# A change to a kernel

A Trainium2 kernel in raw Bass. Each change is traced through the code before it is run; then its result is given, and at the end why.

## The inputs

From the reference program:

~~~python
D_MODEL = 2048
BATCH = 1
SEQ = 256
DEPTH = 1
RMS_EPS = 1e-6
ATTN_HEADS = 16
ATTN_HEAD_DIM = 128
Q_LORA = 512
KV_LORA = 256
IDX_HEADS = 16
IDX_DIM = 64
INDEX_TOPK = 256
Q_BLOCK = 128
SSM_EXPAND = 2
SSM_INNER = SSM_EXPAND * D_MODEL
SSM_HEAD_DIM = 64
SSM_HEADS = SSM_INNER // SSM_HEAD_DIM
SSM_GROUPS = 8
SSM_HEADS_PER_GROUP = SSM_HEADS // SSM_GROUPS
SSM_STATE = 128
SSM_CONV = 4
SSM_CONV_DIM = SSM_INNER + 2 * SSM_GROUPS * SSM_STATE
SSM_CHUNK = 256
PEER_HEADS = 8
PEER_NKEYS = 128
PEER_EXPERTS = PEER_NKEYS * PEER_NKEYS
PEER_KEY_DIM = 128
PEER_TOPK = 16
PEER_BLOCK = 128
IN_WIDTHS = (Q_LORA, KV_LORA, IDX_DIM, IDX_HEADS, SSM_INNER, SSM_CONV_DIM, SSM_HEADS, D_MODEL, D_MODEL)
IN_WIDTH = sum(IN_WIDTHS)
IN_OFFSETS = tuple(int(o) for o in np.cumsum(IN_WIDTHS)[:-1])
kernel_name = "hybrid_dsa_mamba2_peer_block"
_drawn_inputs = setup_inputs
def setup_inputs(seed: int = 0) -> dict:
    key = jax.random.key(seed)
    ks = jax.random.split(key, 26)
    L = DEPTH
    f32 = jnp.float32
    def nrm(k, shape, fan_in):
        return jax.random.normal(k, shape, f32) * (fan_in ** -0.5)
    def gain(k, n):
        return 1.0 + 0.02 * jax.random.normal(k, (L, n), f32)
    dt0 = jnp.exp(jax.random.uniform(ks[13], (L, SSM_HEADS), f32, minval=float(np.log(1e-3)), maxval=float(np.log(1e-1))))
    return {
        "x": jax.random.normal(ks[0], (BATCH, SEQ, D_MODEL), f32),
        "g_norm1": gain(ks[1], D_MODEL),
        "w_in": nrm(ks[2], (L, D_MODEL, IN_WIDTH), D_MODEL),
        "g_cq": gain(ks[3], Q_LORA),
        "g_ckv": gain(ks[4], KV_LORA),
        "w_uq": nrm(ks[5], (L, Q_LORA, ATTN_HEADS * ATTN_HEAD_DIM), Q_LORA),
        "w_ukv": nrm(ks[6], (L, KV_LORA, ATTN_HEADS * 2 * ATTN_HEAD_DIM), KV_LORA),
        "g_qn": gain(ks[7], ATTN_HEAD_DIM),
        "g_kn": gain(ks[8], ATTN_HEAD_DIM),
        "w_iq": nrm(ks[9], (L, Q_LORA, IDX_HEADS * IDX_DIM), Q_LORA),
        "w_o_attn": nrm(ks[10], (L, ATTN_HEADS * ATTN_HEAD_DIM, D_MODEL), ATTN_HEADS * ATTN_HEAD_DIM),
        "conv_w": nrm(ks[11], (L, SSM_CONV, SSM_CONV_DIM), SSM_CONV),
        "conv_b": 0.02 * jax.random.normal(ks[12], (L, SSM_CONV_DIM), f32),
        "dt_bias": dt0 + jnp.log(-jnp.expm1(-dt0)),
        "a_log": jnp.log(jax.random.uniform(ks[14], (L, SSM_HEADS), f32, minval=1.0, maxval=16.0)),
        "d_skip": 1.0 + 0.1 * jax.random.normal(ks[15], (L, SSM_HEADS), f32),
        "g_ssm": gain(ks[16], SSM_INNER),
        "w_o_ssm": nrm(ks[17], (L, SSM_INNER, D_MODEL), SSM_INNER),
        "w_out": nrm(ks[18], (L, D_MODEL, D_MODEL), D_MODEL),
        "g_norm2": gain(ks[19], D_MODEL),
        "w_peer_q": nrm(ks[20], (L, D_MODEL, PEER_HEADS * 2 * PEER_KEY_DIM), D_MODEL),
        "peer_keys": nrm(ks[21], (L, PEER_HEADS, 2, PEER_NKEYS, PEER_KEY_DIM), PEER_KEY_DIM),
        "peer_u": nrm(ks[22], (L, PEER_EXPERTS, D_MODEL), D_MODEL),
        "peer_v": nrm(ks[23], (L, PEER_EXPERTS, D_MODEL), PEER_HEADS),
    }
def setup_inputs(seed=0):
    import zlib
    import numpy as np
    out = dict(_drawn_inputs(seed))
    spreads = {}
    factors = {'g_cq': 3.142,
     'g_ckv': 5.605,
     'g_qn': 6.281,
     'g_kn': 7.519,
     'g_ssm': 16.726,
     'conv_b': 3.958,
     'g_norm2': 7.468}
    for name, (base, spread) in spreads.items():
        noise = np.random.default_rng([zlib.crc32(name.encode()), seed]).standard_normal(out[name].shape)
        drawn = base * np.exp(spread * noise) if base else spread * noise
        out[name] = __import__('jax').numpy.asarray(drawn.astype(out[name].dtype))
    for name, factor in factors.items():
        out[name] = (out[name] * factor).astype(out[name].dtype)
    return out
~~~

## The kernel

This version passes the check below. Parts that the changes do not touch are left out, as marked.

~~~python
from contextlib import ExitStack
import concourse.bass as bass
from concourse import mybir
ALU = mybir.AluOpType
ACT = mybir.ActivationFunctionType
AX = mybir.AxisListType
F32 = mybir.dt.float32
F32R = mybir.dt.float32r
I32 = mybir.dt.int32
BF16 = mybir.dt.bfloat16
U32 = mybir.dt.uint32
P = 128
BANK = 512
PIECE_KC = 2
RING = 4
AHEAD = RING - 1
# ... lines 17 to 27 stand in the diff
EPS = 1e-6
RSQRT_MAGIC = float(0x5F3759DF)
class Steps:
    def __init__(self, eng, sem):
        self.eng, self.sem, self.n, self.offset = eng, sem, 0, 0
    def mark(self, instruction):
        instruction.then_inc(self.sem, 1)
        self.n += 1
        return self.n
    def wait(self, n=None):
        self.eng.wait_ge(self.sem, self.offset + (self.n if n is None else n))
    def wait_apart(self, passed):
        self.wait()
        self.eng.sem_inc(passed, 1)
    def enter(self, index, per_trip, first=0):
        self.n -= first * per_trip
        self.start, self.per = self.n, per_trip
        self.offset, self.first = index * per_trip, first
# ... lines 46 to 48 left out
def hybrid_block(nc, x, g_norm1, w_in, g_cq, g_ckv, w_uq, w_ukv, g_qn, g_kn, w_iq, w_o_attn,
                 conv_w, conv_b, dt_bias, a_log, d_skip, g_ssm, w_o_ssm, w_out,
                 g_norm2, w_peer_q, peer_keys, peer_u, peer_v, out):
    T, D = x.shape[1], x.shape[2]
    NT = T // P
    KC = D // P
# ... lines 55 to 68 left out
    TAPS = conv_w.shape[1]
    PH = peer_keys.shape[1]
    NK = peer_keys.shape[3]
    PK = 16
# ... lines 73 to 102 left out
    top = [(nc.sbuf_base + 63) // 64 * 64]
    most = [0]
    def sb(name, shape, dtype=F32):
        size = 4
        for s in shape[1:]:
            size *= s
        t = nc.alloc_sbuf_tensor_at(name, shape, dtype, offset=top[0])
        top[0] += (size + 31) // 32 * 32
        most[0] = max(most[0], top[0])
        return t
# ... lines 113 to 141 left out
    r_after_bc = top[0]
# ... lines 143 to 167 left out
    top[0] = r_qi
# ... lines 169 to 171 left out
    top[0] = r_attn_end
# ... lines 173 to 175 left out
    top[0] = r_after_bc
# ... lines 177 to 181 left out
    top[0] = r_attn_end
# ... lines 183 to 187 left out
    top[0] = r_after_bc
# ... lines 189 to 209 left out
    UNITS = NT * PH
    top[0] = r_after_y
    x1 = sb("x1", [P, NT, D])
    r_keys = top[0]
    keys = sb("keys", [P, 2 * PH, P])
    top[0] = r_keys
# ... lines 216 to 218 left out
    top[0] = r_bc
    gain2 = sb("gain2", [P, D])
    sq2 = sb("sq2", [P, NT, BANK])
    top[0] -= 4 * NT * BANK
    qp = sb("qp", [P, 2, 4, T])
# ... lines 224 to 229 stand in the diff
    top_f = sb("top_f", [P, 2, 2, PK])
    pair_i = sb("pair_i", [P, 2, PK], U32)
    pair_hl = sb("pair_hl", [P, 2, 2, PK], U32)
    pair_f = sb("pair_f", [P, 2, 2, PK])
    block_ident = sb("block_ident", [P, GROUP])
# ... lines 235 to 239 left out
    eid = sb("eid", [P, UNITS, PK], U32)
# ... lines 241 to 245 left out
    gate_m = sb("gate_m", [P, UNITS, PK])
    iota_k = sb("iota_k", [P, NK])
    iota_ki = sb("iota_ki", [P, NK], I32)
    assert top[0] <= r_after_y
# ... lines 250 to 258 stand in the diff
    dense_raw = sb("dense_raw", [P, 2, D])
    top[0] = r_after_bc
    x1_back = sb("x1_back", [P, NT, D])
    top[0] = r_dense
    hot = sb("hot", [P, HOT_RING, HOT, NK])
    top[0] = r_keys + NT * D * 4
    r_keys_t = top[0]
    u_t = sb("u_t", [P, 2, TURN * P])
    dot_junk = sb("dot_junk", [P, D], BF16)
    top[0] = r_keys_t
    hot_gate = sb("hot_gate", [P, 2, CHUNK, DENSE])
    top[0] = r_late
    pick_hl = sb("pick_hl", [P, 2, UNITS * PK], U32)
    pick_hlf = sb("pick_hlf", [P, 2, UNITS * PK])
# ... lines 273 to 279 stand in the diff
    top[0] = r_ident_end
    cand = sb("cand", [P, 2, PK, PK])
    pick = sb("pick", [P, 2, PK, PK])
    assert top[0] <= r_consts
    top[0] = r_act
    u_slots = sb("u_slots", [P, U_RING, D])
# ... lines 286 to 291 left out
    with ExitStack() as ctx:
        def sem(name):
            return ctx.enter_context(nc.semaphore(name))
        acc = [ctx.enter_context(nc.psum_tensor(f"acc{i}", [P, 2, BANK], F32)) for i in "AB"]
        A, B = acc
        small = ctx.enter_context(nc.psum_tensor("small", [P, 2, BANK], F32))
        pair_d = ctx.enter_context(nc.psum_tensor("pair_d", [P, 2, BANK], F32))
# ... lines 299 to 312 left out
        pool_step = sem("pool_step")
# ... lines 314 to 360 left out
        unit_ids = sem("unit_ids")
# ... lines 362 to 367 left out
        v_ids = sem("v_ids")
# ... lines 369 to 372 left out
        merged = sem("merged")
# ... lines 374 to 378 left out
        iota_ready = sem("iota_ready")
# ... lines 380 to 382 left out
        ut_copied = sem("ut_copied")
        ut_used = sem("ut_used")
        d_taken = sem("d_taken")
        picks_ready = sem("picks_ready")
        picks_turned = sem("picks_turned")
# ... lines 388 to 393 stand in the diff
        U_turn_x = 1
        S0_dve = 1 + 8
# ... lines 396 to 420 left out
        X1_AT = (4, 5)
        SCORES_AT = 0
# ... lines 423 to 428 stand in the diff
        def v_ring(n):
            return n if n < V_IN_U else n - U_RING
        def v_groups(n):
            return n // 4 + 1 if n < V_PAIRS else V_PAIRS // 4 + (n - V_PAIRS) // 2 + 1
        def v_freed(r):
            return v_groups(r if r < V_IN_U else r + U_RING)
        def v_slot(n):
            if V_IN_U <= n < V_IN_U + U_RING:
                return u_slots[:, n - V_IN_U, :]
            return v_slots[:, v_ring(n) % V_RING, :]
        def v_landing(n):
            if V_IN_U <= n < V_IN_U + U_RING:
                return u_landed[n - V_IN_U], (PK * UNITS // U_RING + 1) * 16
            return v_landed[v_ring(n) % V_RING], (v_ring(n) // V_RING + 1) * 16
# ... lines 443 to 452 stand in the diff
                    + sum(m % RING == k % RING and m <= k for m in gates))
        class At:
# ... lines 455 to 477 left out
        def _(sp):
# ... lines 479 to 507 left out
            for i, v in enumerate((dt_bias, a_log, d_skip)):
                sp.dma_start(steps_bc[:, i, :], v[0:1, :].broadcast_to([P, SH])).then_inc(steps_landed, 16)
# ... lines 510 to 547 left out
            for i in range(DENSE):
                if i >= 2:
                    sp.wait_ge(ut_full, U_TURNS * (i - 1))
                dense_block(peer_u, i)
            sp.wait_ge(ut_used, U_TURNS * DENSE)
# ... lines 553 to 555 left out
            sp.wait_ge(hot_used, CHUNKS * HOTS)
# ... lines 557 to 568 left out
        def _(pool):
            steps = Steps(pool, pool_step)
            def select(t, pattern, base, channel, fill):
                steps.wait()
# ... lines 573 to 581 left out
            steps.wait()
# ... lines 583 to 592 left out
            steps.wait()
# ... lines 594 to 611 left out
            steps.wait()
# ... lines 613 to 617 left out
            with pool.Fori(0, SG) as g:
                pool.wait_ge(small_free_dve, g * G_DVE + sf_dve_g)
                pool.dma_start(cum_row[:, :, :].rearrange("p h t -> p (h t)"),
                               cum_dram[bass.ds(g, 1), :].broadcast_to([P, GH * T])).then_inc(cum_landed, 16)
# ... lines 622 to 624 left out
                pool.tensor_copy(gain_g[:, :], columns[:, bass.ds(g * 4 + (5 * CC + KC), 4)]).then_inc(group_ready, 1)
# ... lines 626 to 636 left out
            for d in range(4):
# ... lines 638 to 640 left out
                steps.wait()
# ... lines 642 to 647 left out
            pool.dma_start(gain2[:, :], g_norm2[0:1, :].broadcast_to([P, D])).then_inc(late_landed[2], 16)
            def gather_u(u, k):
                n = PK * u + k
                if n >= U_RING:
                    pool.wait_ge(u_free, n - U_RING + 1)
                    pool.sem_inc(pool_passed, 1)
# ... lines 654 to 656 left out
            def gather_v(n):
# ... lines 658 to 665 left out
                if V_IN_U <= n < V_IN_U + U_RING:
                    pool.wait_ge(u_free, PK * UNITS - U_RING + n - V_IN_U + 1)
                    pool.sem_inc(pool_passed, 1)
                elif n >= V_RING:
                    pool.wait_ge(v_free, v_freed(v_ring(n) - V_RING))
                    pool.sem_inc(pool_passed, 1)
                pool.indirect_dma_start(v_slot(n), None, peer_v[0],
                                        bass.IndirectOffsetOnAxis(ap=v_eid[:, u, m // 4, m % 4:m % 4 + 1], axis=0),
                                        bounds_check=FIRST_DENSE - 1, oob_is_err=False).then_inc(v_landing(n)[0], 16)
            pool.wait_ge(w_used, n_pq)
            steps.mark(pool.memset(v_slots[:, (r_conv - r_v) // (4 * D), 0:(r_bc - r_conv) // 4], 0.0))
# ... lines 677 to 683 stand in the diff
                gather_u(n // PK, n % PK)
            for n in range(PK):
                if n in FIRST_V_AT:
                    v = FIRST_V_AT.index(n)
                    if v == 0:
# ... lines 689 to 707 stand in the diff
            def split(at):
                slot = at.k % RING
# ... lines 710 to 713 left out
                act.activation(w_hi[:, slot, :, 0:w], w_raw[:, slot, :, 0:w], ACT.Copy).then_inc(hi_split, 1)
# ... lines 715 to 719 left out
            def turn_hi(u, bank, dst, gain, first):
                full(u)
                for i in range(2):
                    ins = act.activation(dst[:, first + i, :], small[:, bank, i * T:(i + 1) * T], ACT.Copy,
                                         scale=1.0 if gain is None else gain[:, first + i:first + i + 1])
# ... lines 725 to 740 left out
            act.activation(x_junk2[:, :], x_sb[:, 1, :], ACT.Square, accum_out=ss[:, 1:2]).then_inc(x_squared, 1)
            act.wait_ge(x_rstd, 1)
            act.activation(x_sb[:, 1, :], x_sb[:, 1, :], ACT.Copy, scale=rstd[:, 1:2]).then_inc(xn_ready, 1)
# ... lines 744 to 759 left out
            for n in range(2 * KP + 4):
# ... lines 761 to 782 left out
                if n in (n_idx + 1, n_idx + 3):
                    b = (n - n_idx) // 2
                    done(act, At(n))
                    act.activation(qi_hi[:, 4 * b:4 * b + 4, :].rearrange("p c t -> p (c t)"),
                                   (A, pair_d)[b][:, :, :].rearrange("p b n -> p (b n)"),
                                   ACT.Copy).then_inc(acc_free_act, 1)
                if n == n_idx + 2:
                    turn_hi(U_first + 2, U_first % 2, ckvt_hi, columns[:, c_cqg + 4:c_cqg + 6], 0)
            for h in range(IDXH):
# ... lines 792 to 794 left out
                act.activation(relu[:, h % 2].rearrange("p t s -> p (t s)"), small[:, (U_idx + h) % 2, :],
                               ACT.Relu).then_inc(small_free_act, 1)
                if h == 13:
                    act.wait_ge(da_ready, 1)
                    act.activation(da_split[:, 0:2, :], sp[:, 6, :].rearrange("p (t h) -> p t h", t=NT),
                                   ACT.Copy).then_inc(da_hi, 1)
                if h in BC0_AT:
                    tick(At(n_bc0 + BC0_AT.index(h)))
            def bias_bc(first, ready):
                act.wait_ge(conv_g_ready, ready)
                for c in range(4):
                    o = bc_t[:, c, :] if isinstance(first, int) else bc_t[:, bass.ds(first + c, 1), :].rearrange("p c t -> p (c t)")
                    act.activation(o, chan(pair_d, c), ACT.Identity, bias=conv_g[:, TAPS, c:c + 1],
                                   scale=conv_g[:, TAPS - 1, c:c + 1]).then_inc(conv_biased, 1)
# ... lines 809 to 815 left out
            def trip(j, last=False):
# ... lines 817 to 826 left out
                for k in range(2):
                    tick(at(2 + k))
                    done(act, at(2 + k))
                    ps = (A if k == 0 else B)[:, :, :].rearrange("p t (h n) -> p t h n", h=2)
# ... lines 831 to 837 left out
                for k, (dst, gain) in enumerate(((q_t, q_gain), (q_t, q_gain), (k_t, k_gain), (k_t, k_gain))):
# ... lines 839 to 842 left out
                    act.activation(dst[:, 2 * (k % 2):2 * (k % 2) + 2, :].rearrange("p h t -> p (h t)"),
                                   small[:, k % 2, :], ACT.Copy, scale=gain).then_inc(small_free_act, 1)
# ... lines 845 to 853 left out
                for r in range(2):
                    act.wait_ge(heads_full, j * 2 + (r + 1))
                    act.activation(attn_hi[:, bass.ds(j * 4 + 2 * r, 2), :].rearrange("p h t -> p (h t)"),
                                   A[:, r, :], ACT.Copy).then_inc(turned_hi, 1)
# ... lines 858 to 865 left out
            for i, (b, k) in enumerate(YA_ORDER):
                if i >= J_P - 2:
                    tick(At(n_ya + i))
                if k == KP - 1:
                    done(act, At(n_ya + i))
                    act.activation(ya[:, :, b * BANK:(b + 1) * BANK], (pair_d, B, pair_d, A)[b][:, :, :],
                                   ACT.Copy).then_inc(acc_free_act, 1)
            act.wait_ge(cum_turned, 1)
            act.activation(cum_heads[:, :], pair_d[0:SH, 0, 0:T], ACT.Copy, scale=-1.0).then_inc(cum_copied, 1)
# ... lines 875 to 879 left out
            with act.Fori(0, SG) as g:
# ... lines 881 to 894 left out
                for c in range(4):
                    act.activation(x_ch[:, c, :], chan(B, c), ACT.Identity, bias=conv_g[:, TAPS, c:c + 1],
                                   scale=conv_g[:, TAPS - 1, c:c + 1]).then_inc(conv_biased, 1)
# ... lines 898 to 907 left out
                for t in range(NT):
                    full(use(t))
                    act.activation(x_tok[:, t, :], small[:, t, :], ACT.Copy).then_inc(small_free_act, 1)
# ... lines 911 to 913 left out
                act.activation(z_act[:, :, :], A[:, :, :], ACT.Silu).then_inc(acc_free_act, 1)
# ... lines 915 to 934 left out
            for n in range(4 * KP):
# ... lines 936 to 939 left out
                if b == 1 and k < 2:
                    for r in (2 * k, 2 * k + 1):
                        full(U_late + 8 + r)
                        act.activation(keys_t[:, 4 * r:4 * r + 4, :].rearrange("p c k -> p (c k)"),
                                       small[:, r % 2, :], ACT.Copy).then_inc(small_free_act, 1)
                if b and k in X1_AT:
                    x1_turn(2 * (b - 1) + X1_AT.index(k))
            def unit_softmax(u):
                act.wait_ge(top_ready, u + 1)
                act.activation(gate[:, u, :], pair_v[:, u % 8, :], ACT.Exp, bias=g_max[:, u:u + 1],
# ... lines 950 to 959 stand in the diff
                    full(U_late + 20 + NT * b + t)
                    act.activation(sc[t][:, 4 * b:4 * b + 4, :].rearrange("p c k -> p (c k)"),
                                   small[:, t, :], ACT.Copy, scale=rstd[:, t:t + 1]).then_inc(small_free_act, 1)
            for n in range(4 * KP):
# ... lines 964 to 975 left out
                if k == KP - 1:
                    done(act, At(n_pq + n))
                    act.activation(qp[:, b % 2].rearrange("p c t -> p (c t)"),
                                   (A if b % 2 == 0 else B)[:, :, :].rearrange("p b n -> p (b n)"),
                                   ACT.Copy).then_inc(acc_free_act, 1)
# ... lines 981 to 991 left out
            def unit_gelu(u):
# ... lines 993 to 995 left out
                for lanes, tokens, g, picks in spread_blocks():
                    ins = act.activation(gelu_s[lanes, u % 2, :, g], dots[tokens, u % 2, picks], ACT.Gelu)
                ins.then_inc(gelued, 1)
# ... lines 999 to 1005 stand in the diff
                               ACT.Copy).then_inc(h2_copied, 1)
            def dense_block(b):
                for c in range(U_TURNS):
                    n = U_TURNS * b + c
                    act.wait_ge(ut_full, n + 1)
                    if n >= 2:
# ... lines 1012 to 1025 stand in the diff
            spread_gates(0)
            unit_softmax(1)
            unit_gelu(0)
            spread_ids(1)
            act.wait_ge(w_used, n_all)
            for r in range(KC // 2):
# ... lines 1032 to 1046 stand in the diff
            def split(at):
                slot = at.k % RING
                dve.wait_ge(hi_split, at.count(1))
# ... lines 1050 to 1055 left out
            def step(instruction):
                steps.mark(instruction)
                steps.wait()
# ... lines 1059 to 1068 left out
            def conv_taps(acc_sb, ps, biased, first=None):
                dve.wait_ge(conv_biased, biased)
                for back in range(1, TAPS):
# ... lines 1072 to 1080 left out
                    if back < TAPS - 1:
                        steps.wait()
# ... lines 1083 to 1097 left out
            dve.sem_inc(x_rstd, 1)
            dve.tensor_scalar(x_sb[:, 0, :], x_sb[:, 0, :], rstd[:, 0:1], None, ALU.mult).then_inc(xn_ready, 1)
            dve.wait_ge(small_full, 1)
            dve.tensor_copy(columns[:, :], small[:, 0, 0:COLS]).then_inc(small_free_dve, 1)
# ... lines 1102 to 1108 left out
            for n in range(2 * KP + 1):
# ... lines 1110 to 1121 left out
                if n == 2 * KP - 1:
# ... lines 1123 to 1135 left out
                    steps.wait()
# ... lines 1137 to 1280 left out
            with dve.Fori(0, SG) as g:
# ... lines 1282 to 1319 left out
                for t in range(NT):
                    dve.wait_ge(skip_ready, g * NT + (t + 1))
                    dve.tensor_tensor(y_skip[:, t, :], y_skip[:, t, :], pair_d[:, t, :], ALU.add).then_inc(y_taken, 1)
# ... lines 1323 to 1339 left out
                for d in range(4):
# ... lines 1341 to 1343 left out
                    ps = (A, B, A, pair_d)[d]
                    dve.tensor_tensor(yb[:, :, d * BANK:(d + 1) * BANK], yb[:, :, d * BANK:(d + 1) * BANK],
                                      ps[:, :, :], ALU.add).then_inc(acc_free_dve, 1)
# ... lines 1347 to 1367 left out
            def top_experts(units, between):
# ... lines 1369 to 1371 left out
                def wait():
                    steps.wait_apart(dve_passed)
                def best16(k, vals, idxs, tables):
# ... lines 1375 to 1377 left out
                    wait()
# ... lines 1379 to 1384 left out
                for k in range(2):
# ... lines 1386 to 1388 left out
                    wait()
# ... lines 1390 to 1393 left out
                wait()
                for k in range(2):
# ... lines 1396 to 1398 left out
                    wait()
# ... lines 1400 to 1402 left out
                wait()
                steps.mark(dve.tensor_copy(pair_f[:, 0:n, :, :], pair_hl[:, 0:n, :, :]))
                between()
                wait()
# ... lines 1407 to 1411 left out
                wait()
                for u in range(n):
                    steps.mark(dve.tensor_tensor((cand, pick)[u][:, :, :, :], (cand, pick)[u][:, :, :, :],
                                                 top_f[:, u, :, :].unsqueeze(2).broadcast_to([P, 2, PK, PK]), ALU.mult))
                wait()
                for u in range(n):
                    for c in range(2):
                        steps.mark(dve.tensor_reduce(part[:, c, u, :], (cand, pick)[u][:, c, :, :], AX.X, ALU.add))
                between()
                wait()
                dve.scalar_tensor_tensor(eid[:, all_units, :], part[:, 0, 0:n, :], float(NK), part[:, 1, 0:n, :],
                                         ALU.mult, ALU.add).then_inc(unit_ids, n)
            def some_dots(u, first, n):
                for k in range(first, first + n):
                    i = PK * u + k
                    dve.wait_ge(u_landed[i % U_RING], (i // U_RING + 1) * 16)
                    slot = u_slots[:, i % U_RING, :]
                    if i == PK:
# ... lines 1430 to 1435 left out
            def scale_gates(units):
                n = slice(units[0], units[-1] + 1)
                dve.wait_ge(gate_exp, units[-1] + 1)
                dve.wait_ge(unit_ids, units[-1] + 1)
                step(dve.reciprocal(g_inv[:, n], g_sum[:, n]))
                step(dve.tensor_tensor(gate[:, n, :], gate[:, n, :],
                                       g_inv[:, n].unsqueeze(2).broadcast_to([P, len(units), PK]), ALU.mult))
                dve.scalar_tensor_tensor(gate_m[:, n, :], eid[:, n, :], float(FIRST_DENSE), gate[:, n, :],
                                         ALU.is_lt, ALU.mult).then_inc(scaled, len(units))
            def weights_of(u):
# ... lines 1446 to 1451 left out
                dve.tensor_tensor(weight[:, u % 2, :, :, :].rearrange("p q g i -> p (q g) i"),
                                  block_ident[:, :].unsqueeze(1).broadcast_to([P, PK, GROUP]),
                                  share_s[:, u % 2, :, :].rearrange("p q g -> p (q g)").unsqueeze(2)
                                  .broadcast_to([P, PK, GROUP]), ALU.mult).then_inc(weighed, 1)
            def merge_first():
                dve.wait_ge(v_free, 4 * PH)
                dve.wait_ge(x1_landed, 16 * NT)
                add_first()
            def add_first():
                for i, ps in enumerate((A, B)):
                    cols = x1_back[:, 0, i * 2 * BANK:(i + 1) * 2 * BANK]
                    dve.tensor_tensor(cols, cols, ps[:, :, :].rearrange("p b n -> p (b n)"),
                                      ALU.add).then_inc(merged, 1)
            def merge_dense():
                dve.wait_ge(dense_used, DENSE)
                dve.wait_ge(merged, 2)
                add_first()
            def picks_of():
                ids = eid[:, :, :].rearrange("p u k -> p (u k)")
# ... lines 1471 to 1477 stand in the diff
                t = CHUNK * k // P
                hg = hot_gate[:, k % 2, :, :]
                if k == 0:
                    dve.wait_ge(ut_used, U_TURNS * DENSE)
                    dve.wait_ge(picks_back, 2)
                if k >= 2:
                    dve.wait_ge(hot_used, HOTS * (k - 1))
                step(dve.tensor_tensor(hg, pick_t[:, t, now].unsqueeze(2).broadcast_to([P, CHUNK, DENSE]),
# ... lines 1486 to 1518 stand in the diff
                    cols = x1_back[:, 1, c * BANK:(c + 1) * BANK]
                    dve.tensor_tensor(cols, cols, (small, pair_d)[c // 2][:, c % 2, :], ALU.add).then_inc(merged, 1)
# ... lines 1521 to 1525 left out
            for n in range(FIRST_TOP + 1):
# ... lines 1527 to 1529 left out
                if n == 2:
# ... lines 1531 to 1533 left out
                    dve.sem_inc(rstd2_ready, 1)
# ... lines 1535 to 1565 left out
            weights_of(0)
            scale_gates([1])
            for u in range(1, UNITS):
# ... lines 1569 to 1578 stand in the diff
                    some_dots(u, dotted[0], n)
# ... lines 1580 to 1588 stand in the diff
            def piece(at, width, acc_out, hi, lo, kc, first, last, channels):
                slot = at.k % RING
                pe.wait_ge(lo_split, at.count(1))
                for i in range(PIECE_KC):
                    start, stop = first and i == 0, last and i == PIECE_KC - 1
# ... lines 1594 to 1614 left out
            def transpose_to(out, in_, n=P):
                return pe.transpose(out, in_, ident[0:n, 0:n])
# ... lines 1617 to 1627 left out
            transpose_to(small[:, 0, 4 * CC:COLS], rows[0:n_vec, 2, :], n_vec).then_inc(small_full, 1)
# ... lines 1629 to 1900 left out
            def dense_dots(b):
                def turn_u(c):
                    n = U_TURNS * b + c
                    if n >= 2:
                        pe.wait_ge(ut_copied, n - 1)
                    for i in range(TURN):
                        first = (TURN * c + i) * P
# ... lines 1908 to 1911 left out
                for c in range(U_TURNS):
# ... lines 1913 to 1915 left out
                    pe.wait_ge(ut_copied, n + 1)
                    if c == 0 and b >= 2:
                        pe.wait_ge(d_taken, b - 1)
                    for i in range(TURN):
                        kc = TURN * c + i
                        ins = pe.matmul(pair_d[:, 0, b % 2 * T:(b % 2 + 1) * T], u_t[:, n % 2, i * P:(i + 1) * P],
                                        h2_t[:, kc, :], start=kc == 0, stop=kc == KC - 1)
                    ins.then_inc(ut_used, 1)
# ... lines 1924 to 1960 stand in the diff
            def beside(period):
                if period == 0:
                    pe.wait_ge(h2_ready, NT)
                    for r in range(KC // 2):
                        turn_h2(r)
# ... lines 1966 to 1983 stand in the diff
                    for first in range(0, 4, together):
                        group = range(first, first + together)
                        for g in group:
                            pe.wait_ge(*v_landing(n + g))
                        for c in range(4):
                            ps = ((A, B), (small, pair_d))[t][c // 2]
# ... lines 1990 to 2020 left out
~~~

## The check

Each version is built for the chip and then run in the instruction-level simulator with its race detector on. The run must end, and the outputs must be finite and agree with the reference within bounds. A version can fail by a data race, a semaphore race, a deadlock, NaN or inf, wrong values, a read of memory that it has not written, or a refusal by the build. The simulator fills memory that was never written with NaN and refuses most reads of bytes that still belong to an earlier tile.

## Change 1, to the kernel above

~~~diff
--- before.py
+++ after.py
@@ -17,11 +17,12 @@
 U_RING = 4
 V_RING = 8
 GROUP = 32
-DENSE = 16
+DENSE = 24
+DENSE_HEAD = 16
 TURN = 4
 HOT = 8
-HOT_RING = 6
-CHUNK = 32
+HOT_RING = 4
+CHUNK = 16
 NEG = -1.0e30
 FAR = 3.0e38
 TAKEN = -3.4e38
@@ -224,6 +225,7 @@
     top[0] = r_after_bc
     q_act_hi = sb("q_act_hi", [P, KC, T], F32R)
     q_act_lo = sb("q_act_lo", [P, KC, T], F32R)
+    r_sc_first = top[0]
     sc_first = sb("sc_first", [P, 2 * PH, NK])
     top_v = sb("top_v", [P, 2, 2, PK])
     top_i = sb("top_i", [P, 2, 2, PK], U32)
@@ -250,9 +252,15 @@
     FIRST_DENSE = (NK - DENSE) * NK
     PICKS = PH * PK
     x1_dram = nc.dram_tensor("x1_dram", (T, D), F32, kind="Internal").ap()
-    assert DENSE * T <= NT * D and NT * PICKS == UNITS * PK
+    assert NT * PICKS == UNITS * PK
     top[0] = r_after_y
-    dense_a = sb("dense_a", [P, DENSE, T])
+    dense_head = sb("dense_head", [P, DENSE_HEAD, T])
+    assert top[0] <= r_keys
+    top[0] = r_sc_first
+    dense_tail = sb("dense_tail", [P, DENSE - DENSE_HEAD, T])
+    assert top[0] <= r_sc_first + 2 * PH * NK * 4
+    def dense_a(b, tokens):
+        return dense_head[:, b, tokens] if b < DENSE_HEAD else dense_tail[:, b - DENSE_HEAD, tokens]
     top[0] = r_after_bc
     h2_t = sb("h2_t", [P, KC, T])
     r_dense = top[0]
@@ -273,7 +281,7 @@
     pick_t = sb("pick_t", [P, 6, P])
     assert top[0] <= r_late + 2 * PH * NK * 4
     top[0] = r_late
-    assert r_dense + HOT_RING * HOT * NK * 4 <= r_after_bc + 2 * KC * T * 4 + 2 * PH * NK * 4
+    assert r_dense + HOT_RING * HOT * NK * 4 <= r_sc_first
     sc = [sc_first, sb("sc_last", [P, 2 * PH, NK])]
     v_eid = sb("v_eid", [P, UNITS, PK // 4, 4], U32)
     weight = sb("weight", [P, 2, PK // 4, 4, GROUP])
@@ -388,6 +396,7 @@
         picks_back = sem("picks_back")
         hot_gated = sem("hot_gated")
         hot_ready = sem("hot_ready")
+        hot_squared = sem("hot_squared")
         hot_used = sem("hot_used")
         a_ready = sem("a_ready")
         dense_used = sem("dense_used")
@@ -423,6 +432,8 @@
         LEAD = PK + 3
         def top_units(u):
             return range(2 * u, 2 * u + 2) if u < 8 else range(0)
+        def last_top(u):
+            return top_units(u) and top_units(u)[-1] == UNITS - 1
         V_IN_U = PK * (UNITS - 1)
         FIRST_V_AT = (PK - 3, PK - 1)
         V_PAIRS = V_IN_U - 4
@@ -443,10 +454,23 @@
         U_TURNS = D // (TURN * P)
         CHUNKS = T // CHUNK
         HOTS = CHUNK // HOT
-        PICKS_AT, CHUNKS_AT, DENSE_V_AT = 33, 36, 44
-        MERGE_DOT, HOT_DOT, GATED_LAG = 151, 164, 11
+        U_AT, PICKS_AT, CHUNKS_AT, DENSE_V_AT = 4, 27, 28, 36
+        MERGE_DOT, GATE_DOT, WEIGH_DOT, LAST_MERGE_DOT = 149, 131, 135, 244
+        CHUNKS_EACH = 2
         def dense_u(period):
-            return period // 2 if period < 2 * DENSE and period % 2 else None
+            return period - U_AT if 0 <= period - U_AT < DENSE else None
+        def dense_v(period):
+            n = period - DENSE_V_AT
+            first = n + (n + 1) // 4
+            return range(min(first, DENSE), min(first + (2 if n % 4 == 2 else 1), DENSE)) if n >= 0 else range(0)
+        def gate_bank(c):
+            return ((small, pair_d) if c < CHUNKS // 2 else (A, B))[c % 4 // 2][:, c % 2, :]
+        def spread(u):
+            for n in range(4):
+                for i in range(4):
+                    g = (i + n) % 4
+                    lanes, tokens = slice(i * GROUP, (i + 1) * GROUP), slice(g * GROUP, (g + 1) * GROUP)
+                    yield v_eid[lanes, u, :, g], eid[tokens, u, 4 * i:4 * i + 4]
         def gate_loads(trips, k):
             gates = range(2 * KP, 3 * KP)
             return (trips * sum(m % RING == k % RING for m in gates)
@@ -677,7 +701,9 @@
             steps.mark(pool.iota(iota_ki[:, :], pattern=[[1, NK]], base=0, channel_multiplier=0))
             steps.wait()
             pool.sem_inc(pool_passed, 1)
-            pool.tensor_copy(iota_k[:, :], iota_ki[:, :]).then_inc(iota_ready, 1)
+            steps.mark(pool.tensor_copy(iota_k[:, :], iota_ki[:, :]))
+            steps.wait()
+            pool.sem_inc(iota_ready, 1)
             def next_u(n):
                 if n % PK == 0:
                     pool.wait_ge(unit_ids, n // PK + 1)
@@ -689,19 +715,29 @@
                         pool.wait_ge(v_ids, 1)
                     gather_v(v)
                 next_u(n)
+            def spread_ids(u):
+                if u >= 2:
+                    for n, (lanes, ids) in enumerate(spread(u)):
+                        if n % 4 == 0 and n:
+                            steps.wait()
+                        steps.mark(pool.tensor_copy(lanes, ids))
+                    steps.wait()
+                    pool.sem_inc(v_ids, 1)
+                else:
+                    pool.wait_ge(v_ids, u + 1)
             sent = PK
             for n in range(len(FIRST_V_AT), PK * UNITS):
                 ahead = 0 if n < 4 else n + PK - 3 if n < V_RING else n + min(LEAD + 1, PK - 3 + (n - V_RING) // 2)
                 for k in range(sent, min(ahead, PK * UNITS)):
                     next_u(k)
                 sent = max(sent, ahead)
-                if n % PK == 0:
-                    pool.wait_ge(v_ids, n // PK + 1)
+                if n % PK == 0 and n < V_IN_U:
+                    spread_ids(n // PK)
                 if not V_IN_U <= n < V_IN_U + U_RING:
                     gather_v(n)
                 if V_IN_U - U_RING <= n < V_IN_U:
                     if n == V_IN_U - U_RING:
-                        pool.wait_ge(v_ids, UNITS)
+                        spread_ids(UNITS - 1)
                     gather_v(n + U_RING)
         @block.scalar
         def _(act):
@@ -950,10 +986,8 @@
                                accum_out=g_sum[:, u:u + 1]).then_inc(gate_exp, 1)
             def spread_ids(u):
                 act.wait_ge(unit_ids, u + 1)
-                for g in range(4):
-                    for i in range(4):
-                        ins = act.activation(v_eid[i * GROUP:(i + 1) * GROUP, u, :, g],
-                                             eid[g * GROUP:(g + 1) * GROUP, u, 4 * i:4 * i + 4], ACT.Copy)
+                for lanes, ids in spread(u):
+                    ins = act.activation(lanes, ids, ACT.Copy)
                 ins.then_inc(v_ids, 1)
             def query_scores(b):
                 for t in range(NT):
@@ -999,7 +1033,6 @@
             def selected(u):
                 for v in top_units(u):
                     unit_softmax(v)
-                    spread_ids(v)
             def copy_h2(r):
                 act.wait_ge(h2_turned, r + 1)
                 act.activation(h2_t[:, 2 * r:2 * r + 2, :].rearrange("p c t -> p (c t)"), small[:, r % 2, :],
@@ -1012,14 +1045,35 @@
                         act.wait_ge(ut_used, n - 1)
                     act.activation(u_t[:, n % 2, :], small[:, n % 2, :], ACT.Copy).then_inc(ut_copied, 1)
                 act.wait_ge(ut_used, U_TURNS * (b + 1))
-                act.activation(dense_a[:, b, :], pair_d[:, 0, b % 2 * T:(b % 2 + 1) * T], ACT.Gelu).then_inc(d_taken, 1)
+                act.activation(dense_a(b, slice(0, T)), pair_d[:, 0, b % 2 * T:(b % 2 + 1) * T], ACT.Gelu).then_inc(d_taken, 1)
             def dense_blocks(period):
                 if dense_u(period) is not None:
                     dense_block(dense_u(period))
             def copy_picks():
                 act.wait_ge(picks_turned, 1)
-                act.activation(pick_t[:, 0:4, :].rearrange("p c t -> p (c t)"), A[:, 0, :], ACT.Copy).then_inc(picks_back, 1)
-                act.activation(pick_t[:, 4:6, :].rearrange("p c t -> p (c t)"), A[:, 1, 0:T], ACT.Copy).then_inc(picks_back, 1)
+                act.activation(pick_t[:, 0:4, :].rearrange("p c t -> p (c t)"), small[:, 0, :],
+                               ACT.Copy).then_inc(picks_back, 1)
+                act.activation(pick_t[:, 4:6, :].rearrange("p c t -> p (c t)"), small[:, 1, 0:T],
+                               ACT.Copy).then_inc(picks_back, 1)
+            def hot_of(j):
+                if j == 0:
+                    act.wait_ge(iota_ready, 1)
+                    act.wait_ge(picks_back, 2)
+                if j >= HOT_RING:
+                    act.wait_ge(hot_used, j - HOT_RING + 1)
+                for i in range(HOT):
+                    t, token = (HOT * j + i) // P, (HOT * j + i) % P
+                    ins = act.activation(hot[:, j % HOT_RING, i, :], iota_k[:, :], ACT.Square,
+                                         bias=pick_t[:, 2 + t, token:token + 1])
+                ins.then_inc(hot_squared, 1)
+                act.wait_ge(hot_squared, j + 1)
+                act.activation(hot[:, j % HOT_RING, :, :], hot[:, j % HOT_RING, :, :], ACT.Relu, scale=-1.0,
+                               bias=iota_k[:, 1:2]).then_inc(hot_ready, 1)
+            def hots(period):
+                first = (period - CHUNKS_AT) * CHUNKS_EACH * HOTS
+                if 0 <= first < CHUNKS * HOTS:
+                    for j in range(first, first + CHUNKS_EACH * HOTS):
+                        hot_of(j)
             for g in range(4):
                 lanes = slice(g * GROUP, (g + 1) * GROUP)
                 act.activation(block_ident[lanes, :], ident[lanes, lanes], ACT.Copy)
@@ -1032,15 +1086,15 @@
                 copy_h2(r)
             act.wait_ge(spilled, 16 * NT)
             for u in range(UNITS):
-                selected(u + 1)
-                for q in (0, 1):
+                for q in range(4):
                     dense_blocks(4 * u + q)
-                if 4 * u + 1 == PICKS_AT:
-                    copy_picks()
+                    hots(4 * u + q)
+                    if q == 1:
+                        selected(u + 1)
                 if u + 1 < UNITS:
                     unit_gelu(u + 1)
-                for q in (2, 3):
-                    dense_blocks(4 * u + q)
+                if 4 * u + 3 == PICKS_AT:
+                    copy_picks()
         @block.vector
         def _(dve):
             steps = Steps(dve, dve_step)
@@ -1471,7 +1525,7 @@
                 steps.mark(dve.tensor_scalar(pick_hl[:, 0, :], ids, 7, None, ALU.logical_shift_right))
                 step(dve.tensor_scalar(pick_hl[:, 1, :], ids, NK - 1, None, ALU.bitwise_and))
                 steps.mark(dve.tensor_scalar(pick_hlf[:, 0, :], pick_hl[:, 0, :], -float(NK - DENSE), None, ALU.add))
-                step(dve.tensor_copy(pick_hlf[:, 1, :], pick_hl[:, 1, :]))
+                step(dve.tensor_scalar(pick_hlf[:, 1, :], pick_hl[:, 1, :], -1.0, None, ALU.mult))
                 dve.sem_inc(picks_ready, 1)
             def gates_of(k):
                 now = slice(CHUNK * k % P, CHUNK * k % P + CHUNK)
@@ -1486,33 +1540,27 @@
                                        iota_k[:, 0:DENSE].unsqueeze(1).broadcast_to([P, CHUNK, DENSE]), ALU.is_equal))
                 dve.tensor_tensor(hg, hg, pick_t[:, 4 + t, now].unsqueeze(2).broadcast_to([P, CHUNK, DENSE]),
                                   ALU.mult).then_inc(hot_gated, 1)
-            def hot_of(j):
-                t, first = HOT * j // P, HOT * j % P
-                if j >= HOT_RING:
-                    dve.wait_ge(hot_used, j - HOT_RING + 1)
-                dve.tensor_tensor(hot[:, j % HOT_RING, :, :],
-                                  pick_t[:, 2 + t, first:first + HOT].unsqueeze(2).broadcast_to([P, HOT, NK]),
-                                  iota_k[:, :].unsqueeze(1).broadcast_to([P, HOT, NK]),
-                                  ALU.is_equal).then_inc(hot_ready, 1)
-            def weigh_dense(k):
-                dve.wait_ge(hot_used, HOTS * (k + 1))
-                a = dense_a[:, :, CHUNK * k:CHUNK * (k + 1)]
-                dve.tensor_tensor(a, a, (A, B)[k % 4 // 2][:, k % 2, 0:CHUNK * DENSE]
-                                  .rearrange("p (t b) -> p b t", b=DENSE), ALU.mult).then_inc(a_ready, 1)
+            def weigh_dense(c):
+                if c == 0:
+                    dve.wait_ge(d_taken, DENSE)
+                dve.wait_ge(hot_used, HOTS * (c + 1))
+                tokens = slice(CHUNK * c, CHUNK * (c + 1))
+                gates = gate_bank(c)[:, 0:CHUNK * DENSE].rearrange("p (t b) -> p b t", b=DENSE)
+                for a, b in ((dense_head, slice(0, DENSE_HEAD)), (dense_tail, slice(DENSE_HEAD, DENSE))):
+                    dve.tensor_tensor(a[:, :, tokens], a[:, :, tokens], gates[:, b, :], ALU.mult).then_inc(a_ready, 1)
             def after_dot(i):
+                n = i - GATE_DOT
+                if n >= 0 and n % 2 == 0 and n // 2 < CHUNKS:
+                    if n == 0:
+                        dve.wait_ge(iota_ready, 1)
+                    gates_of(n // 2)
+                n = i - WEIGH_DOT
+                if n >= 0 and n % 2 == 0 and n // 2 < CHUNKS:
+                    weigh_dense(n // 2)
                 if i == MERGE_DOT:
                     merge_first()
-                j = i - HOT_DOT
-                if 0 <= j < CHUNKS * HOTS:
-                    if j == 0:
-                        dve.wait_ge(iota_ready, 1)
-                    if j % HOTS == 0:
-                        gates_of(j // HOTS)
-                    hot_of(j)
-                if j >= GATED_LAG and (j - GATED_LAG) % HOTS == 0 and (j - GATED_LAG) // HOTS < CHUNKS:
-                    if j == GATED_LAG:
-                        dve.wait_ge(d_taken, DENSE)
-                    weigh_dense((j - GATED_LAG) // HOTS)
+                if i == LAST_MERGE_DOT:
+                    merge_dense()
             def merge_last():
                 for c in range(4):
                     dve.wait_ge(summed, c + 1)
@@ -1569,10 +1617,8 @@
                 some_dots(u, 0, 4)
                 if u >= 2:
                     weights_of(u - 1)
-                    if top_units(u - 1):
+                    if top_units(u - 1) and not last_top(u - 1):
                         scale_gates(top_units(u - 1))
-                        if u == PH:
-                            picks_of()
                 dotted = [4]
                 def next_dots():
                     n = 1 if u == 1 else 2
@@ -1580,9 +1626,11 @@
                     dotted[0] += n
                 if top_units(u):
                     top_experts(top_units(u), next_dots)
+                    if last_top(u):
+                        scale_gates(top_units(u))
+                        picks_of()
                 some_dots(u, dotted[0], PK - dotted[0])
             weights_of(UNITS - 1)
-            merge_dense()
             merge_last()
         @block.tensor
         def _(pe):
@@ -1924,37 +1972,40 @@
             def turn_picks():
                 pe.wait_ge(picks_ready, 1)
                 pe.wait_ge(scaled, UNITS)
-                pe.wait_ge(merged, 2)
+                pe.wait_ge(ut_copied, U_TURNS * DENSE)
                 for c in range(2):
                     for t in range(NT):
                         at = (NT * c + t) * P
-                        transpose_to(A[:, 0, at:at + P], pick_hlf[:, c, t * PICKS:(t + 1) * PICKS])
+                        transpose_to(small[:, 0, at:at + P], pick_hlf[:, c, t * PICKS:(t + 1) * PICKS])
                 for t in range(NT):
-                    ins = transpose_to(A[:, 1, t * P:(t + 1) * P],
+                    ins = transpose_to(small[:, 1, t * P:(t + 1) * P],
                                        gate[:, t * PH:(t + 1) * PH, :].rearrange("p u k -> p (u k)"))
                 ins.then_inc(picks_turned, 1)
-            def dense_gates(k):
-                if k == 0:
+            def dense_gates(c):
+                if c == 0:
+                    pe.wait_ge(d_taken, DENSE)
                     pe.wait_ge(picks_back, 2)
-                if k >= 4:
-                    pe.wait_ge(a_ready, k - 3)
-                pe.wait_ge(hot_gated, k + 1)
-                o = (A, B)[k % 4 // 2][:, k % 2, :]
-                for j in range(HOTS * k, HOTS * (k + 1)):
+                if c == CHUNKS // 2:
+                    pe.wait_ge(merged, 2)
+                if c >= 4:
+                    pe.wait_ge(a_ready, 2 * (c - 3))
+                pe.wait_ge(hot_gated, c + 1)
+                o = gate_bank(c)
+                for j in range(HOTS * c, HOTS * (c + 1)):
                     pe.wait_ge(hot_ready, j + 1)
                     for i in range(HOT):
                         n = (HOT * j + i) % CHUNK
                         ins = pe.matmul(o[:, n * DENSE:(n + 1) * DENSE], hot[:, j % HOT_RING, i, :],
-                                        hot_gate[:, k % 2, n, :], start=True, stop=True)
+                                        hot_gate[:, c % 2, n, :], start=True, stop=True)
                     ins.then_inc(hot_used, 1)
             def dense_sums(i):
                 if i == 0:
-                    pe.wait_ge(a_ready, CHUNKS)
+                    pe.wait_ge(a_ready, 2 * CHUNKS)
                 pe.wait_ge(dense_landed[i % 2], (DENSE // 2 + i // 2 + 1) * 16)
                 for t in range(NT):
                     for c in range(4):
                         ps = ((A, B), (small, pair_d))[t][c // 2]
-                        ins = pe.matmul(ps[:, c % 2, :], dense_a[:, i, t * P:(t + 1) * P],
+                        ins = pe.matmul(ps[:, c % 2, :], dense_a(i, slice(t * P, (t + 1) * P)),
                                         dense_raw[:, i % 2, c * BANK:(c + 1) * BANK],
                                         start=t == 0 and i == 0, stop=t == 0 and i == DENSE - 1, skip_group_check=True)
                 ins.then_inc(dense_used, 1)
@@ -1966,18 +2017,19 @@
                     pe.wait_ge(h2_copied, KC // 2)
                 if dense_u(period) is not None:
                     dense_dots(dense_u(period))
-                if period == 2 * DENSE - 1:
-                    pe.wait_ge(d_taken, DENSE)
                 if period == PICKS_AT:
                     turn_picks()
-                if 0 <= period - CHUNKS_AT < CHUNKS:
-                    dense_gates(period - CHUNKS_AT)
-                if 0 <= period - DENSE_V_AT < DENSE:
-                    dense_sums(period - DENSE_V_AT)
+                for c in range(CHUNKS_EACH * (period - CHUNKS_AT), CHUNKS_EACH * (period - CHUNKS_AT + 1)):
+                    if 0 <= c < CHUNKS:
+                        dense_gates(c)
+                for i in dense_v(period):
+                    dense_sums(i)
             pe.wait_ge(small_free_act, sf_act_l + 4 + 4 * NT)
             for u in range(UNITS):
                 t, h = u // PH, u % PH
                 pe.wait_ge(weighed, u + 1)
+                if u == PH:
+                    pe.wait_ge(a_ready, 2 * (CHUNKS // 2))
                 for q in range(4):
                     n = PK * u + 4 * q
                     together = 4 if n < V_PAIRS else 2
~~~

### Trace

1. Hunks in order.
- Constants: `DENSE` 24, `DENSE_HEAD` 16, `HOT_RING` 4, `CHUNK` 16.
- `r_sc_first` marks `sc_first`.
- `dense_a` splits into `dense_head` and `dense_tail`, the tail over `sc_first`.
- The `hot` assert is tightened.
- New semaphore `hot_squared`.
- `last_top`.
- New schedule constants, `dense_u`, `dense_v`, `gate_bank`, `spread`.
- Pool: `iota_ready` by `sem_inc`; Pool `spread_ids` writes `v_eid` and raises `v_ids`.
- ScalarE: `spread_ids` uses `spread`; `selected` drops it; Gelu into `dense_a(b)`; `copy_picks` from `small`; `hot_of` moved here; loop reordered.
- VectorE: negated `pick_hlf[:, 1]`; `weigh_dense`, `after_dot`; `picks_of` and `merge_dense` moved.
- TensorE: `turn_picks` into `small`; `dense_gates`, `dense_sums`, `beside`; wait at `u == PH`.

2. Numbers. T=256, KC=16, UNITS=16, U_TURNS=4, CHUNKS=16, HOTS=2. Dense u blocks 0..23 fall in periods 4..27, picks in 27, chunks two per period in 28..35. `dense_v`: n=0 gives 0, n=1 gives 1, n=2 gives 2,3, n=3 gives 4, n=4 gives 5; n=18 gives 22,23; n=19 is empty. Each block is summed once, in periods 36..54.

3. Space. `dense_head` is 16384 bytes, equal to `x1`. `dense_tail` is 8192 bytes, equal to `sc_first`. `r_dense` is `r_after_bc`+16384; `hot` takes 16384 and ends at `r_sc_first`; `dense_raw` ends there too, so neither overlaps the tail. `hot_gate` shrinks from 4096 to 3072 bytes. A gate chunk is 384 fp32, inside a bank. The asserts hold.

4. Does the Gelu into `dense_tail` overtake VectorE's reads of `sc_first`? Block 16 is period 20. `sc_first` holds units 0..7, whose last selection is `top_experts` at u=3. ScalarE ran `selected(3)` in period 9, with `act.wait_ge(top_ready, 8)`, which follows the first-level reads of units 6 and 7 by the names. The increment line is left out; the printed order favours safety.

5. Pool `spread_ids(u)`, reading `eid`. At n=16u, `ahead` exceeds 16u, so `next_u(16u)` has already passed `pool.wait_ge(unit_ids, u + 1)`. At n=236 `sent` is past 240, so `unit_ids` 16 was met. Each round of four copies uses lanes i=0..3 and tokens g=(i+n)%4, disjoint both ways, with `steps.wait()` between rounds and before the gathers. Each unit has its own `v_eid` region. Reads and writes are ordered.

6. Legality of the Pool copy. `pool.tensor_copy(lanes, ids)` reads partitions 32g.. and writes 32i.., with a destination step of 4 words. The Trainium skill, GPSIMD Engine Reference, states that each core serves its own 16 partitions in ordinary compute; it does not state whether a shifted copy is refused. This stays open, as a refusal or wrong indices.

7. `v_ids`. ScalarE raises it for units 0 and 1, Pool for 2..15. Waits: `>= 1` before the first gather, `>= 2` at n=16. Pool's first increment, at n=32, follows its own wait for 2. ScalarE's second increment waits for `unit_ids` 2, as before the change. No wait is met by a Pool increment.

8. `iota_ready` reaches 1 after the copy's mark is waited; ScalarE (j=0) and VectorE (n=0) both wait for it.

9. ScalarE `hot_of(j)`. Value: (iota − lo)² with bias −lo, then Relu(1 − square), since `iota_k[:, 1:2]` is 1 on each partition: 1 at the match, 0 elsewhere. The Relu waits `hot_squared` j+1. Slot reuse for j≥4 waits `hot_used` j−3, which follows `hot_ready` j−3, so the older Relu is complete. `act.wait_ge(picks_back, 2)` covers the bias read. `hot` overlays `dense_raw`: TensorE's transposes of block 23 precede `picks_turned`, and the v loads wait `hot_used` 32.

10. `turn_picks` into `small`. `ut_copied` 96 means ScalarE has read its last `u_t` bank. `copy_picks` comes after period 27's block, then chunk 0 waits `picks_back` 2 and `d_taken` 24, freeing `small` and `pair_d` bank 0. The gate copy at `pick_t[:, 4:6]` reads 256 columns, all written.

11. Gate banks. Chunks 0..7 cycle small0, small1, pair_d0, pair_d1; chunks 8..15 cycle A0, A1, B0, B1. Chunk c≥4 waits `a_ready` 2(c−3), both multiplies of chunk c−4. Chunk 8 waits `merged` 2. `dense_sums(0)` waits 32. Tile 1's v sums start at period 32 in `small` and `pair_d`, after `a_ready` 16. Each gate matmul has `start=True` on its own columns; PSUM — Partial Sum Buffer in the Trainium skill says that clears bits, not data. Those clears in A/B come after tile 0's merge. Period 32's start flags are left out.

12. Progress around the picks. VectorE runs `picks_of` in u=7, after `scale_gates([14, 15])`, which needs `gate_exp` 16. ScalarE gives it in `selected(7)`, period 25, needing `top_ready` 16 and TensorE through period 25; that needs `weighed` 7, made at VectorE u=7 after dot 115. `turn_picks` in period 27 then proceeds. `scaled` totals 1+1+14=16.

13. Progress around the chunks. Period 28 needs `weighed` 8: `weights_of(7)` after dot 131. `gates_of(0)` runs after dot 131, just before, waiting on `picks_back`, i.e. TensorE period 27 and ScalarE after `unit_gelu(7)`; neither needs `weighed` 8. `gates_of(k)` is at dot 131+2k, `weigh_dense(c)` at 135+2c. `weigh_dense(7)` is at 149; `weights_of(8)` is after dot 147, so `weighed` 9 precedes it and chunks 6, 7 of period 31 need only `weighed` 8. `gates_of(8)` at 147 waits `hot_used` 14, chunk 6: reachable. At 149 `gates_of(9)`, `weigh_dense(7)`, then `merge_first` (`v_free` 32). `gates_of(10)` at 151 waits chunk 8, period 32, whose `a_ready` 16 and `merged` 2 are given. `gates_of(15)` at 161 needs period 34, `weigh_dense(15)` at 165 needs period 35. ScalarE: `weights_of(7)` needs `unit_gelu(7)`, done before the hots; `unit_gelu(8)` follows hots j≤15, needing `hot_used` 12, chunk 5, `gates_of(5)` at 141. `unit_gelu(9)` follows j=31, needing chunk 13, dot 157; `weights_of(9)` is after 163. No cycle among these three.

14. Does Pool feed the dots? TensorE period 28 needs v 112..115. Dots to 149 need u gathers to 149; `ahead` is n+20, so u 149 goes out at n=130, after v 129, which waits `v_free` of v 121, period 30. Period 30 completes, with chunks 4 and 5 at worst, needing `gates_of(5)` at 141 and `a_ready` 4 at 137. Dot 141 is issued at n=122, after v 121, freed by period 28. Dot 135 needs v 115 issued only. Dot 165: n=146, v 145, period 34, chunks to 13, dot 157. Dot 244: `merge_dense` waits period 54; `weighed` 14 came after dot 227; v 219 is issued without later dots, as u 239 needs `u_free` 236. The chain advances.

15. `merged`: 2 from `merge_first`, 2 from `merge_dense` (after `dve.wait_ge(merged, 2)`), then `merge_last`, in the old order. In `weigh_dense` the two multiplies write different tensors. The dots per unit at `u == 7` are unchanged.

16. Weighing. No printed line shows a certain fault. The riskiest new access is Pool's partition-shifted copy into `v_eid`: its ordering is closed by `steps.wait()` before `pool.sem_inc(v_ids, 1)`, its legality is open. Next come the `dense_tail` overlay, closed by `top_ready`, and Pool increments issued directly after a wait on `v_ids` and `iota_ready`. The forecast is a pass, with moderate confidence.

Verdict before the run: it passes the check (chance of passing: 57 in 100).

### Result

The version failed with a data race.

~~~text
RaceCondition: Serialization hazard (Pool instruction with Q7 core 2 reading SBUF partitions 32-47 then Pool instruction with Q7 core 0 reading SBUF partitions 32-47): the earlier instruction completes at semaphore $171 >= 208 and engine Pool has only waited for $171 >= 192 when the current instruction issues; two Q7 cores both reading, or both writing, the same 16 SBUF partitions at the same time can corrupt data and hang the Pool engine (seen on trn2 hardware). Make the Pool engine wait for the earlier instruction's completion before it issues the current one.
Earlier instruction:
I-1613 :  PL DMACopy out=[dt.float32@u_slots_172_set:[[8192, 128], [1, 2048]]] in=[dt.float32@in_peer_u_dram_set:[[2048, 16384], [1, 2048]], dt.uint32@eid_146_set+48:[[256, 128], [1, 1]], R[Pool_val_13311_1611]] queue=qPoolDynamic mode=Copy oob_is_err=False cce_op=AluOpType.bypass single_packet=False ant_dge_precooked=False  update:S[u_landed0]+=16
Current instruction:
I-1645 :  PL TensorCopy out=[dt.uint32@v_eid_168_set+8225:[[256, 32], [4, 4]]] in=[dt.uint32@eid_146_set+8228:[[256, 32], [1, 4]]]  update:S[pool_step]++1
~~~

## Trying a fix

The first instruction is the Pool gather of `gather_u` for n=48: `eid` offset 48, slot 0, `u_landed` 13*16=208. The second is change 1's `pool.tensor_copy(lanes, ids)` in `spread_ids(2)`, i=1, g=1: `eid` offset 8228 is partition 32, element 36. Q7 cores count from the operand's start, so core 0 reads partitions 32-47, which core 2 reads for the gather. At n=32 `ahead` is 52, so gathers 48..51 are out; Pool's waits reach 192 only. `steps.wait()` covers the copies, not gathers. The v gathers read `v_eid` on the same partitions. Before its first copy Pool must wait for the last gather of every u slot and v slot, at both call sites. Waiting there keeps the spread on Pool; the closing `steps.wait()` already covers later gathers.

~~~diff
--- before.py
+++ after.py
@@ -716,6 +716,10 @@
                     gather_v(v)
                 next_u(n)
-            def spread_ids(u):
+            def spread_ids(u, issued):
                 if u >= 2:
+                    for k in range(sent - U_RING, sent):
+                        pool.wait_ge(u_landed[k % U_RING], (k // U_RING + 1) * 16)
+                    for v in range(issued - V_RING, issued):
+                        pool.wait_ge(*v_landing(v))
                     for n, (lanes, ids) in enumerate(spread(u)):
                         if n % 4 == 0 and n:
@@ -733,10 +737,10 @@
                 sent = max(sent, ahead)
                 if n % PK == 0 and n < V_IN_U:
-                    spread_ids(n // PK)
+                    spread_ids(n // PK, n)
                 if not V_IN_U <= n < V_IN_U + U_RING:
                     gather_v(n)
                 if V_IN_U - U_RING <= n < V_IN_U:
                     if n == V_IN_U - U_RING:
-                        spread_ids(UNITS - 1)
+                        spread_ids(UNITS - 1, n + 1)
                     gather_v(n + U_RING)
         @block.scalar
~~~

At n=32 the waits name u 48..51 and v 24..31; at n=236 they name u 252..255 and v 229..236. Each is the newest gather of its slot and already issued, so the waits need no other engine and should add no deadlock. Later increments of those semaphores are issued after the waits. Within a round, cores 0 and 1 keep separate halves of each quadrant. The remaining risk is a fault hidden until now in the chunk schedule, the overlays or the values. Chance of passing: 66 in 100.

The patched version passed the check.

The run confirms that, with landing waits for u and v gathers at both call sites, the race is gone and the values agree in the simulator; the patched version was not run on a chip. It cures the fault and keeps the spread on Pool, but gives up the overlap between those gathers and the copies. No run tested the v waits or the second call site alone, so neither is proven necessary.

## Why change 1 failed

The rule comes from the message: two Q7 cores must not both read, or both write, the same 16 partitions at once, even where the bytes differ. Before the change ScalarE spread every unit's ids, so no Q7 core took part in those copies. The message reports corruption and hangs on trn2 hardware; this kernel was not run on the chip.

The trace in hindsight. Step 5 closed with "Reads and writes are ordered" after comparing the copies with each other, with the writer of `eid` and with later v gathers. It never listed the earlier neighbours on Pool, though the `next_u(k)` loop stands directly above `spread_ids(n // PK)`. A gather raises its landing semaphore, not `pool_step`.

Step 6 took the Q7 cores to own fixed partitions and doubted only shifted copies, but the reported copy is unshifted, partitions 32..63 on both sides. In a Pool compute instruction the cores are counted from the operand's start partition, so core k handles partitions start+16k to start+16k+15. Step 16 named the right lines but closed them with `steps.wait()`, which covers no gather.

The feared refusal or wrong indices did not occur: the patched version keeps the Pool copies, shifted ones included, and passed.

Step 14 is off by one: v 219 follows u 238, which needs `u_free` 235.

To carry over. When a compute instruction moves to Pool, list the Pool instructions before and after it, indirect gathers included, and work out which Q7 core serves which 16 partitions of each. Where different cores both read, or both write, the same 16 partitions, Pool must have waited for the earlier instruction's completion before it issues the later one, even where the bytes differ. For a gather that is its landing count.
